# A change to a kernel

A Trainium2 kernel in raw Bass. Each change is traced through the code before it is run; then its result is given, and at the end why.

## The inputs

From the reference program:

~~~python
D_MODEL = 1024
BATCH = 1
SEQ = 512
DEPTH = 1
CHUNK = 64
MEM_LEN = 256
EPS = 1e-6
NEG = -1e30
FOX_HEAD_DIM = 64
D_FOX = 3 * D_MODEL // 4
FOX_HEADS = D_FOX // FOX_HEAD_DIM
Q_BLOCK = 128
D_S5 = 3 * D_MODEL // 4
S5_GROUP = 16
S5_GROUPS = D_S5 // S5_GROUP
S5_STATE = 64
D_MEM = D_MODEL // 2
MEM_HEADS = 4
MEM_HEAD_DIM = D_MEM // MEM_HEADS
N_BRANCH = 3
IN_SIZES = (D_FOX, D_FOX, D_FOX, FOX_HEADS, D_FOX,
            D_S5, D_S5,
            D_MEM, D_MEM,
            N_BRANCH * D_MODEL)
N_IN = sum(IN_SIZES)
DEPTH_2 = 2
HEAD_DIM = 64
A_Q_HEADS = 8
A_KV_HEADS = 2
B_GROUPS = ((128, 1), (512, 4), (2048, 16))
B_HEADS = 4
N_B = len(B_GROUPS)
D_FF = 4 * D_MODEL
GRID_W = 64
ROPE_THETA = 10000.0
A_Q_W = A_Q_HEADS * HEAD_DIM
A_KV_W = A_KV_HEADS * HEAD_DIM
B_W = B_HEADS * HEAD_DIM
IN_SIZES_2 = [A_Q_W, A_KV_W, A_KV_W] + [B_W] * (3 * N_B) + [D_MODEL, D_MODEL]
IN_W = sum(IN_SIZES_2)
IN_SPLITS = [int(v) for v in np.cumsum(IN_SIZES_2)[:-1]]
def setup_inputs(seed=0):
    out = dict(first_inputs(seed))
    for name, value in second_inputs(seed + 1).items():
        if name != "x":
            out[name + "_2"] = value
    return out
def setup_inputs(seed=0):
    import zlib
    import numpy as np
    out = dict(_drawn_inputs(seed))
    spreads = {}
    factors = {'g_norm': 8.0,
     'g_mem_norm': 8.0,
     'g_final': 2.84,
     'b_merge': 8.0,
     'lam_re': 64.0,
     'lam_im': 64.0,
     'log_step': 64.0,
     's5_b_re': 64.0,
     's5_b_im': 64.0,
     's5_c_re': 64.0,
     's5_c_im': 64.0,
     'b_glu': 8.0,
     'g_mix_2': 5.105,
     'q_norm_a_2': 8.0,
     'k_norm_a_2': 8.0,
     'q_norm_b_2': 8.0,
     'k_norm_b_2': 8.0}
    for name, (base, spread) in spreads.items():
        noise = np.random.default_rng([zlib.crc32(name.encode()), seed]).standard_normal(out[name].shape)
        drawn = base * np.exp(spread * noise) if base else spread * noise
        out[name] = __import__('jax').numpy.asarray(drawn.astype(out[name].dtype))
    for name, factor in factors.items():
        out[name] = (out[name] * factor).astype(out[name].dtype)
    return out
~~~

## The kernel

This version passes the check below. Parts that the changes do not touch are left out, as marked.

~~~python
import math
import numpy as np
import concourse.bass as bass
from concourse import mybir
F32 = mybir.dt.float32
F32R = mybir.dt.float32r
I32 = mybir.dt.int32
ALU = mybir.AluOpType
ACT = mybir.ActivationFunctionType
AX_X = mybir.AxisListType.X
P = 128
SEQ = 512
TT = SEQ // P
D = 1024
KD = D // P
# ... lines 16 to 30 left out
LAYERS = 2
A_H, HD, B_H = 8, 64, 4
# ... lines 33 to 44 left out
        self.sem = sem
        self.total = 0
class Stage:
    def __init__(self, K, entry, tensor_entry):
        self.K = K
        self.entry = {e: entry for e in K.seen}
# ... lines 51 to 58 left out
        def _(e):
            for sem, value in self.entry[name].values():
                if self.K.seen[name].get(sem.name, 0) < value:
                    self.K.seen[name][sem.name] = value
                    e.wait_ge(sem, value)
            f(e)
# ... lines 65 to 80 left out
        self.last = {}
        self.seen = {e: {} for e in ("sync", "tensor", "vector", "scalar")}
        self.rms_count = 0
# ... lines 84 to 86 left out
    def sig(self, name):
        if name not in self.signals:
            self.signals[name] = Signal(self.nc.alloc_semaphore(name))
        return self.signals[name]
    def link(self, engine, name, ins):
        s = self.sig(name)
        s.total += 1
        ins.then_inc(s.sem, 1)
        engine.wait_ge(s.sem, s.total)
    def stage(self, entry=None, tensor_entry=None):
        return Stage(self, dict(self.last if entry is None else entry), tensor_entry)
    def close(self, **last):
        for engine, signal in last.items():
            self.last[engine] = (signal.sem, signal.total)
# ... lines 101 to 117 left out
        split = [j for j in range(i, len(self.slabs)) if self.slabs[j][3]]
# ... lines 119 to 121 left out
    def weight_here(self, engine, key):
        if key[1] is None:
            self.slab_here(engine, key[0])
        else:
            engine.wait_ge(self.sig("half_split").sem, self.half_of[key[0]] + min(key[1] + 1, 2))
# ... lines 127 to 133 left out
    for i, (src, _, _, _) in enumerate(K.slabs):
        for turn in K.sync_turns.get(i, ()):
# ... lines 136 to 151 left out
    for i, (_, _, w, split) in enumerate(K.slabs):
# ... lines 153 to 170 left out
    K.first = {}
    def add(name, w, rows, col0, cols, split=True, part=None, pairs=False, width=SLAB_W):
# ... lines 173 to 191 left out
    K.ada_after = {}
    K.ada_slab = {}
# ... lines 194 to 199 left out
        last = len(K.slabs) - 1
        key = (last, 1) if K.slabs[last][3] else (last, None)
        K.ada_after[key] = len(K.slabs)
        K.ada_slab[len(K.slabs)] = (l, i)
        K.done[len(K.slabs)] = (K.sig("ada_scaled").sem, l * 24 + i + 1)
# ... lines 205 to 226 left out
        for b, (pw, rows) in enumerate((("w_proj_fox", 768), ("w_proj_s5", 768), ("w_proj_mem", 512))):
# ... lines 228 to 257 left out
        ins = K.nc.scalar.activation(w[:, k, :], w[:, k, :], ACT.Copy, scale=K.c_act[:, k:k + 1])
# ... lines 259 to 267 left out
def ada_sum(K, pe, slab):
# ... lines 269 to 273 left out
    for c in range(2):
        ins = K.nc.tensor.matmul(K.ps[:, 7, 2 * (n % 2) + c:2 * (n % 2) + c + 1], K.ada_acc[:, n % 2, c * P:(c + 1) * P],
                                 K.ones[:, 0:1], start=True, stop=True)
    ins.then_inc(K.sig("ada_summed").sem, 1)
def ada_take(K, e, slab):
    l, i = K.ada_slab[slab]
    n = l * 24 + i
# ... lines 281 to 287 stand in the diff
    after = after or {}
    N = len(tiles)
    final = {}
    for n, t in enumerate(tiles):
        for m in t:
            if m[5] is not None:
                final[m[5]] = n
                K.weight_used(m[5], made.sem, m0 + n + 1)
    ada = {}
    for key, n in final.items():
        if key in K.ada_after:
            ada.setdefault(max(n - 2, 0), []).append(K.ada_after[key])
    if ada and dve is None:
        raise ValueError("ada's slabs belong to stages in which VectorE takes the tiles")
    bufs = (7 if ada else 8) // banks
    both = act is not None and dve is not None
    on = [n for n in range(N) if act_on is None or act_on(n)]
    acted = lambda n: sum(1 for x in on if x <= n)
    def view(n):
        b = (n % bufs) * banks
        return ps[:, b:b + banks, :]
    with K.stage(entry, arriving[2] if arriving else tensor_entry) as block:
# ... lines 310 to 342 stand in the diff
            @block.scalar
            def _(e):
                j = 0
                for n in range(N):
                    if not both or n in on:
                        e.wait_ge(made.sem, m0 + n + 1)
                        if both and j >= act_lead:
                            e.wait_ge(taken.sem, t0 + on[j - act_lead] + 1)
                        act(e, n, view(n)).then_inc((between if both else taken).sem, 1)
                        j += 1
                    for s in ada.get(n, []):
                        ada_scale(K, e, s)
        if dve is not None:
            @block.vector
            def _(e):
                for n in range(N):
                    e.wait_ge(made.sem, m0 + n + 1)
                    if both:
                        e.wait_ge(between.sem, b0 + acted(n))
                    dve(e, n, view(n)).then_inc(taken.sem, 1)
                    for s in ada.get(n - 2, []):
                        ada_take(K, e, s)
                    for s in ada.get(n, []):
                        ada_add(K, e, s)
                for s in ada.get(N - 2, []) + ada.get(N - 1, []):
                    ada_take(K, e, s)
# ... lines 369 to 372 left out
        K.close(scalar=between)
    n_ada = sum(len(x) for x in ada.values())
    K.sig("ada_taken").total += n_ada
    K.close(tensor=made, vector=taken)
    if n_ada:
        K.close(ada=K.sig("ada_taken"))
class Stream:
    def __init__(self, K, tiles, banks, take, arriving=None, also=None):
        self.K, self.tiles, self.banks, self.take_one = K, tiles, banks, take
        self.arriving, self.also = arriving, also
        self.made, self.taken = K.sig("stream_made"), K.sig("stream_taken")
        self.m0, self.t0 = self.made.total, self.taken.total
        self.fed = self.took = 0
        self.seen = set()
        self.size = len(tiles[0])
        for n, t in enumerate(tiles):
            for m in t:
                K.weight_used(m[5], self.made.sem, self.m0 + n + 1)
        self.made.total += len(tiles)
        self.taken.total += len(tiles)
    def feed(self, pe, upto):
# ... lines 394 to 402 stand in the diff
                    pe.wait_ge(self.taken.sem, self.t0 + before[-1] + 1)
            if key not in self.seen:
                self.seen.add(key)
                K.weight_here(pe, key)
            out = K.ps[0:rows, self.banks[n], cols[0]:cols[1]]
            ins = K.nc.tensor.matmul(out, lhsT, rhs, start=start, stop=stop)
            if stop:
                ins.then_inc(self.made.sem, 1)
# ... lines 411 to 421 left out
def column_tiles(K, slab0, n_tiles, kt, rhs, n=SEQ, bank=0):
    out = []
    for m in range(n_tiles):
        s = slab0
        for _ in range(m // 2):
            s = K.next_slab(s)
        c = (m % 2) * P
        if K.slabs[s][3]:
            hi, lo = K.half(s, m % 2)
            rh, rl = rhs
# ... lines 432 to 438 left out
def token_tiles(K, slab, x):
    hi, lo = K.whole(slab)
    xh, xl = x
    out = []
    for t in range(TT):
        pairs = [p for k in range(KD) for p in ((xh[:, k, t * P:(t + 1) * P], hi[:, k, :]),
                                                (xl[:, k, t * P:(t + 1) * P], hi[:, k, :]),
# ... lines 446 to 457 stand in the diff
    rt = K.region(f"root{K.rms_count}", [P, 2, SEQ], 53248)
    tmp = K.region(f"normed{K.rms_count}", [P, 2, SEQ], 57344)
    root_, rstd = rt[:, 0, 0:n], rt[:, 1, 0:n]
    pair = isinstance(dst, tuple)
    ready, used, root, scaled, high, low = (K.sig(s) for s in (
# ... lines 463 to 490 stand in the diff
        @block.vector
# ... lines 492 to 504 stand in the diff
                if k >= 2 and pair:
                    e.wait_ge(low.sem, l0 + k - 1)
                out = tmp[:, k % 2, 0:n] if pair else dst[:, k, 0:n]
                v.scalar_tensor_tensor(out, src[:, k, 0:n], gain[:, k:k + 1], rstd,
                                       ALU.mult, ALU.mult).then_inc(scaled.sem, 1)
                if pair and k >= 1:
# ... lines 511 to 518 stand in the diff
    before = dict(K.last)
    K.close(scalar=root, vector=scaled)
    if pair:
# ... lines 522 to 527 stand in the diff
    names = ("scores_made", "max_made", "exp_made", "sum_inverted", "probs_made", "probs_turned", "turned_copied",
             "values_made", "values_copied")
    S, M, X, I, Q, T, C, V, N = (K.sig(s) for s in names)
    s0, mm0, x0, i0, q0, t0, c0, v0, n0 = (g.total for g in (S, M, X, I, Q, T, C, V, N))
    U = len(steps)
    wide = max(st["width"] for st in steps) > 512
# ... lines 534 to 597 left out
                            ins = nc.tensor.matmul(s_view(i, u, w)[:, w - P:w], K.ident_half, st["diagonal"],
                                                   start=False, stop=True)
# ... lines 600 to 711 left out
        def turn(pool):
            for i in range(U):
                normalised(pool, i)
# ... lines 715 to 721 left out
    K.close(tensor=V, scalar=C, vector=N)
def exact_exp(K, e, out, x, t, n, p):
    v = K.nc.vector
    step = lambda ins: K.link(e, "dve_step", ins)
# ... lines 726 to 739 left out
    step = lambda ins: K.link(e, "dve_step", ins)
# ... lines 741 to 746 left out
    nc, R = K.nc, K.region
# ... lines 748 to 777 left out
    tmp = R("rotated", [P, G6, NC5], 46720)
# ... lines 779 to 796 left out
    K.fox = dict(qA=qA, kA=kA, vS=vS, forget=forget, causal=causal)
    bb1, bb2 = B1, B2
    ps = K.ps
    loaded, ready, turned, acted = (K.sig(s) for s in ("s5_loaded", "s5_ready", "s5_turned", "s5_acted"))
    spread = K.sig("log_step_spread")
    with K.stage() as block:
        @block.scalar
        def _(e):
            e.dma_start(lamn[:, 0, 0:P5], T["lam_re"][0]).then_inc(loaded.sem, 16)
            e.dma_start(lamn[:, 0, P5:P], T["lam_re"][0]).then_inc(loaded.sem, 16)
            e.dma_start(lamn[:, 1, 0:P5], T["lam_im"][0]).then_inc(loaded.sem, 16)
            e.dma_start(lamn[:, 1, P5:P], T["lam_im"][0]).then_inc(loaded.sem, 16)
            e.dma_start(lscol[:, :], T["log_step"].rearrange("l g -> g l")).then_inc(loaded.sem, 16)
            e.dma_start(B1[0:P5, :, :], T["s5_b_re"][0].rearrange("g p h -> p g h")).then_inc(loaded.sem, 16)
            e.dma_start(B1[P5:P, :, :], T["s5_b_im"][0].rearrange("g p h -> p g h")).then_inc(loaded.sem, 16)
            e.dma_start(crow[:, :, 0:P5], T["s5_c_re"][0].rearrange("(t g) h p -> (g h) t p", t=6)
                        ).then_inc(loaded.sem, 16)
            e.dma_start(crow[:, :, P5:P], T["s5_c_im"][0].rearrange("(t g) h p -> (g h) t p", t=6)
                        ).then_inc(loaded.sem, 16)
    arriving = rms_stage(K, K.xT, SEQ, K.g_norm, K.hT)
    tiles = []
# ... lines 818 to 827 left out
    sq, sk, sv = K.scratch_q, K.scratch_k, K.scratch_v.rearrange("(t p) n -> p t n", p=P)
# ... lines 829 to 849 left out
        rows = staged[:, slot:slot + 2, :].rearrange("p a n -> p (a n)")
# ... lines 851 to 918 left out
        rows = K.scratch_f.rearrange("(o h) n -> o (h n)", o=1).broadcast_to([P, FOX_H * SEQ])
# ... lines 920 to 927 left out
    before = dict(K.last)
# ... lines 929 to 1226 left out
    K.close(vector=d_done, tensor=stream.made, scalar=gelu)
    arriving = (gelu, 0, {}, 1)
    tiles = []
# ... lines 1230 to 1238 left out
        K.link(e, "dve_step", v.scalar_tensor_tensor(th[n % 2], th[n % 2], 1.0, yP[:, n, :], ALU.add, ALU.mult))
# ... lines 1240 to 1242 left out
    tiles_stage(K, tiles, 1, act=glu_act, dve=glu_dve, arriving=arriving, act_lead=2)
    K.close(loads=qb)
# ... lines 1245 to 1247 left out
    nc, R = K.nc, K.region
    v = nc.vector
    xn = R("xn", [P, TT, D], 0)
    rows = R("rows", [P, 2, P], 24576)
# ... lines 1252 to 1254 left out
    at = {}
    r = 0
    for name, n in vec:
        at[name] = r
# ... lines 1259 to 1262 left out
        def _(sp):
            sp.dma_start(K.const[:, :], T["const_main"]).then_inc(ld.sem, 16)
            sp.dma_start(xn[:, :, :], T["x"][0].rearrange("(t p) d -> p t d", p=P)).then_inc(ld.sem, 16)
            for name, n in vec:
                a = T[name]
                a = a.rearrange("l (r n) -> (l r) n", n=P) if len(a.shape) == 2 else a.rearrange("(r n) -> r n", n=P)
                sp.dma_start(rows[at[name]:at[name] + n, 0, :], a).then_inc(ld.sem, 16)
            sp.dma_start(rows[0:96, 1, :], T["b_ada_2"].rearrange("l (r n) -> (l r) n", n=P)).then_inc(ld.sem, 16)
            sp.dma_start(K.b_forget[:, :], T["b_forget"].rearrange("l h -> h l")).then_inc(ld.sem, 16)
        @block.vector
        def _(e):
            v.memset(K.eps[:, :], EPS).then_inc(K.sig("eps_set").sem, 1)
    ld.total += 16 * (4 + len(vec))
    K.sig("eps_set").total += 1
    K.close(loads=ld, vector=K.sig("eps_set"))
    tiles = [[(0, P, 0, rows[0:n_rows, 0, :], None, None, True, True),
              (0, P, P, rows[0:96, 1, :], None, None, True, True)]]
# ... lines 1280 to 1285 left out
    tiles_stage(K, tiles, 1, dve=take)
    col = lambda name, n, off=0: K.cols[:, 0, at[name] + off:at[name] + off + n]
    K.g_norm, K.g_mem_norm, K.g_final = col("g_norm", 8), col("g_mem_norm", 8), col("g_final", 8)
    K.s5_d = col("s5_d", 6)
    K.g_mix = [col("g_mix_2", 8, 8 * l) for l in range(LAYERS)]
    K.g_mlp = [col("g_mlp_2", 8, 8 * l) for l in range(LAYERS)]
    K.c_col = col("c_2", 8)
    K.b_ada = [K.cols[:, 1, 48 * l:48 * l + 48] for l in range(LAYERS)]
# ... lines 1294 to 1296 left out
        def _(e):
            v.tensor_scalar(K.half_b_glu[:, :], col("b_glu", 6), 0.5, None, ALU.mult)
            v.tensor_scalar(K.half_b_merge[:, :], col("b_merge", 24), 0.5, None, ALU.mult).then_inc(ha.sem, 1)
        @block.scalar
        def _(e):
            nc.scalar.activation(K.c_act[:, :], K.c_col, ACT.Silu).then_inc(si.sem, 1)
    ha.total += 1
    si.total += 1
    K.close(vector=ha, scalar=si)
def fox_stages(K, T, away):
    nc, R = K.nc, K.region
# ... lines 1308 to 1311 left out
    K.ident_half = ident_half[:, :]
    K.sig("x_back").total += 16
    K.close(store=away, x_back=K.sig("x_back"))
# ... lines 1315 to 1317 left out
        def _(e):
            v.tensor_copy(causal_half[:, :], causal[:, :])
            v.tensor_copy(ident_half[:, :], K.ident).then_inc(halves.sem, 1)
    halves.total += 1
    K.close(halves=halves)
    probs = R("fox_probs", [P, 3, 2, SEQ], 61440)
    turned = R("fox_turned", [P, 2, 2, SEQ], 87552)
# ... lines 1325 to 1346 left out
        t0, t1 = tmp[:, n % 4, 0, :], tmp[:, n % 4, 1, :]
        K.link(e, "dve_step", v.scalar_tensor_tensor(t1, t0, 1.0, ps[:, 0, :], ALU.add, ALU.mult))
        return v.scalar_tensor_tensor(y[:, n, :], y[:, n, :], 0.5, t1, ALU.mult, ALU.mult)
    tiles_stage(K, column_tiles(K, K.first[slab], n_tiles, KD, K.hT), 1, act=act, dve=dve)
def mem_stages(K, T):
    nc, R = K.nc, K.region
# ... lines 1353 to 1357 left out
    tiles = column_tiles(K, K.first["mk"], 4, KD, memT, n=MEM)
# ... lines 1359 to 1372 left out
    tiles_stage(K, tiles, 1, dve=dve)
    probs = R("mem_probs", [P, 3, 2, MEM], 40960)
    turned = R("mem_turned", [P, 2, 2, MEM], 49152)
# ... lines 1376 to 1389 left out
    tiles = []
    for mp in range(n_pairs):
        for b, (src, kt) in enumerate(branches):
# ... lines 1393 to 1409 left out
        t0, t1 = tmp[:, n % 4, 0, :], tmp[:, n % 4, 1, :]
        if b == 0:
            return v.scalar_tensor_tensor(merged[:, m, :], t0, 1.0, ps[:, 1, :], ALU.add, ALU.mult)
        K.link(e, "dve_step", v.scalar_tensor_tensor(t1, t0, 1.0, ps[:, 1, :], ALU.add, ALU.mult))
# ... lines 1414 to 1417 left out
        K.link(e, "dve_step", v.tensor_copy(parts[0][:, m, :], merged[:, m, :]))
        return v.tensor_tensor(parts[1][:, m, :], merged[:, m, :], parts[0][:, m, :].bitcast(F32), ALU.subtract)
    tiles_stage(K, merge_tiles(K, branches, 4, names), 2, act=act, dve=dve)
def block_one(K, T):
# ... lines 1422 to 1431 left out
        def _(e):
            e.dma_start(away, K.y_s5[:, :, :]).then_inc(sv.sem, 16)
            e.dma_start(K.xT[:, :, :], K.scratch_x.rearrange("(t p) n -> p t n", p=P)).then_inc(K.sig("x_back").sem, 16)
# ... lines 1435 to 1440 left out
        def _(e):
            e.dma_start(memn[:, :, :], T["mem"][0].rearrange("(t p) d -> p t d", p=P)).then_inc(ml.sem, 16)
            e.dma_start(K.y_s5[:, :, :], away).then_inc(sr.sem, 16)
# ... lines 1444 to 1453 left out
    K.close(back=sr)
    merged = R("merged", [P, KD, SEQ], 0)
    tmp = R("merge_tmp", [P, 4, 2, SEQ], 16384)
# ... lines 1457 to 1473 stand in the diff
    v = nc.vector
    TC = R(f"TC{l}", [P, 8, TT, HD], 4096)
    TS = R(f"TS{l}", [P, 8, TT, HD], 4096 + 8192)
    tok = R(f"tok{l}", [P, 9, TT, SLAB_W], 22528)
# ... lines 1478 to 1482 left out
    rl, td = K.sig("rope_loaded"), K.sig("rope_tables")
    r0 = rl.total
    before = dict(K.last)
    with K.stage() as block:
        @block.vector
        def _(e):
            e.wait_ge(rl.sem, r0 + 16 * 9)
            for i in range(8):
# ... lines 1491 to 1495 left out
                for lo in range(0, HD, 2 * half):
                    for x, y in ((lo, lo + half), (lo + half, lo)):
                        gs = gn[:, i, y:y + half].unsqueeze(1).broadcast_to([P, TT, half])
                        ins = v.scalar_tensor_tensor(TS[:, i, :, x:x + half], rope[:, a + 1, :, x:x + half], sc, gs,
# ... lines 1500 to 1504 left out
    first = K.first[f"qkv{l}"]
# ... lines 1506 to 1513 left out
    for i in range(12):
        K.weight_used((first + i, 2), MA.sem, b["qkv_made"] + i + 1)
    with K.stage(before, arriving[2]) as block:
        @block.tensor
        def _(pe):
            for i in range(12):
                if i >= 4:
                    if n_before(i - 3):
                        pe.wait_ge(SC.sem, b["qkv_scaled"] + n_before(i - 3))
                    vt = v_before(i - 3) + (1 if i - 4 >= 2 else 0)
# ... lines 1524 to 1535 stand in the diff
        @block.scalar
        def _(e):
            for i in range(12):
# ... lines 1539 to 1593 left out
def turn_stage(K, turn, stream, paces):
    nc, ps = K.nc, K.ps
    made, acted, taken = (K.sig(s) for s in ("turn_made", "turn_acted", "turn_taken"))
    m0, a0, t0 = made.total, acted.total, taken.total
# ... lines 1598 to 1600 left out
    with K.stage(tensor_entry={}) as block:
# ... lines 1602 to 1618 left out
        def _(e):
            e.wait_ge(K.sig("x_spilled").sem, K.sig("x_spilled").total)
            stream.take(e, paces[0])
            for n in range(len(turn)):
                if n < ACTED:
                    e.wait_ge(made.sem, m0 + n + 1)
                    nc.scalar.activation(turn[n][1], ps[:, n % BUFS, :], ACT.Copy).then_inc(acted.sem, 1)
                stream.take(e, paces[n + 1])
        @block.vector
        def _(e):
            for n in range(ACTED, len(turn)):
                e.wait_ge(made.sem, m0 + n + 1)
                nc.vector.tensor_copy(turn[n][1], ps[:, n % BUFS, :]).then_inc(taken.sem, 1)
    made.total += len(turn)
# ... lines 1633 to 1652 stand in the diff
                        ).then_inc(rl.sem, 16)
            src = [T["q_norm_a_2"][l:l + 1, :], T["k_norm_a_2"][l:l + 1, :]]
            for gi in range(3):
# ... lines 1656 to 1664 stand in the diff
        def _(e):
            e.dma_start(sx, K.xT[:, :, :]).then_inc(xs.sem, 16)
    xs.total += 16
    qkv_stage(K, l, rope, gn, arriving)
# ... lines 1669 to 1683 left out
    turn = []
# ... lines 1685 to 1694 left out
    turned = R(f"turned_a{l}", [P, 2, 2, SEQ], 76800)
# ... lines 1696 to 1701 left out
        def _(e):
            e.dma_start(mask[:, :, :], T["const_mask"].bitcast(mybir.dt.bfloat16).rearrange("p (t n) -> p t n", t=TT)
                        ).then_inc(ml.sem, 16)
# ... lines 1705 to 1721 left out
    turned = [R(f"turned_b{k}{l}", [P, 2, 768], at) for k, at in enumerate((0, 76800))]
    steps = []
    for h in range(B_H // 2):
        for i in range(TT):
            def scores(u, c, n, h=h, i=i):
                rows = slice(u * HD, (u + 1) * HD)
# ... lines 1728 to 1730 left out
            def bias(u, i=i):
# ... lines 1732 to 1735 left out
            steps.append(dict(width=768, chunks=[(0, 256), (256, 256), (SEQ, P), (SEQ + P, P)], scores=scores,
                              bias=bias, diagonal=None, values=values, place=place, whole=whole, apart=True,
# ... lines 1738 to 1742 left out
    split = (R(f"mixed_high{l}", [P, KD, SEQ], 10240, F32R), R(f"mixed_low{l}", [P, KD, SEQ], 65536, F32R))
# ... lines 1744 to 1756 left out
    before, xb, mt = dict(K.last), K.sig("x_back"), K.sig("tile_taken")
    gated = mt.total
    tiles_stage(K, tiles, 2, dve=mix_dve)
    with K.stage(before) as block:
        @block.scalar
        def _(e):
            e.wait_ge(mt.sem, gated + 4)
            e.dma_start(K.xT[:, :, :], sx).then_inc(xb.sem, 16)
    xb.total += 16
    K.close(x_back=xb)
# ... lines 1767 to 1778 stand in the diff
    for what, q in FF_ORDER:
        if what == 2:
            after[len(tiles)] = ended[q]
        for c in range(4):
# ... lines 1783 to 1790 left out
    def ff_dve(e, n, ps):
        what, q, m, j = place[n]
        if what == 2:
            x = residual(m, ps, ada[:, 40:48])
# ... lines 1795 to 1801 stand in the diff
        K.link(e, "dve_step", v.tensor_copy(hi, sq))
        return v.tensor_tensor(lo, sq, hi.bitcast(F32), ALU.subtract)
    tiles_stage(K, tiles, 1, act=ff_act, dve=ff_dve, act_on=lambda n: place[n][0] == 1, after=after,
                arriving=arriving)
# ... lines 1806 to 1819 left out
        def _(sp):
            for j in range(TT):
                sp.dma_start(out[0].rearrange("(i j) d -> i j d", j=4)[:, j, :], K.xo[:, j, :]).then_inc(st.sem, 16)
            sp.wait_ge(st.sem, 16 * TT)
def build(nc, T, out):
    K = Kit(nc)
    K.const = nc.alloc_sbuf_tensor("const", [P, 3 * P + 64], F32)
    K.ident, K.ones, K.swap = (K.const[:, i * P:(i + 1) * P] for i in range(3))
    K.counts = K.const[:, 3 * P:3 * P + 64]
    K.cols = nc.alloc_sbuf_tensor("cols", [P, 2, P], F32)
    K.eps = nc.alloc_sbuf_tensor("eps", [P, 1], F32)
    K.one = K.ones[:, 0:1]
    K.b_forget = nc.alloc_sbuf_tensor("b_forget_col", [FOX_H, 1], F32)
    K.half_b_glu = nc.alloc_sbuf_tensor("half_b_glu", [P, 6], F32)
    K.half_b_merge = nc.alloc_sbuf_tensor("half_b_merge", [P, 24], F32)
# ... lines 1835 to 1841 stand in the diff
    K.negmax = nc.alloc_sbuf_tensor("negmax", [P, 4, 2], F32)
    K.rowmax = nc.alloc_sbuf_tensor("rowmax", [P, 4, 2], F32)
    K.xT = nc.alloc_sbuf_tensor("xT", [P, KD, SEQ], F32)
    K.hT = tuple(nc.alloc_sbuf_tensor(f"hT_{x}", [P, KD, SEQ], F32R) for x in ("high", "low"))
# ... lines 1846 to 1852 left out
    K.scratch_q = nc.dram_tensor("scratch_q", (768, SEQ), F32, kind="Internal").ap()
    K.scratch_k = nc.dram_tensor("scratch_k", (768, SEQ), F32, kind="Internal").ap()
    K.scratch_v = nc.dram_tensor("scratch_v", (SEQ, 768), F32, kind="Internal").ap()
    K.scratch_f = nc.dram_tensor("scratch_f", (FOX_H, SEQ), F32, kind="Internal").ap()
    K.scratch_y = nc.dram_tensor("scratch_y", (768, SEQ), F32, kind="Internal").ap()
    def region(name, shape, offset, dtype=F32):
        return nc.alloc_sbuf_tensor_at(name, shape, dtype, offset=base + offset)
# ... lines 1860 to 1869 left out
        def _(sp):
            load_weights(K, sp)
        @block.gpsimd
        def _(pool):
            split_weights(K, pool)
# ... lines 1875 to 1923 left out
~~~

## The check

Each version is built for the chip and then run in the instruction-level simulator with its race detector on. The run must end, and the outputs must be finite and agree with the reference within bounds. A version can fail by a data race, a semaphore race, a deadlock, NaN or inf, wrong values, a read of memory that it has not written, or a refusal by the build. The simulator fills memory that was never written with NaN and refuses most reads of bytes that still belong to an earlier tile.

## Change 1, to the kernel above

~~~diff
--- before.py
+++ after.py
@@ -281,7 +281,8 @@
     e.wait_ge(K.sig("ada_summed").sem, n + 1)
     K.nc.vector.tensor_tensor(K.ada[:, l, 2 * i:2 * i + 2], K.ps[:, 7, 2 * (n % 2):2 * (n % 2) + 2],
                               K.b_ada[l][:, 2 * i:2 * i + 2], ALU.add).then_inc(K.sig("ada_taken").sem, 1)
-def tiles_stage(K, tiles, banks, act=None, dve=None, act_on=None, after=None, entry=None, arriving=None, tensor_entry=None, act_lead=4):
+def tiles_stage(K, tiles, banks, act=None, dve=None, act_on=None, after=None, entry=None, arriving=None, tensor_entry=None, act_lead=4,
+                also=None):
     nc, ps = K.nc, K.ps
     made, taken, between = (K.sig(s) for s in ("tile_made", "tile_taken", "act_to_dve"))
     m0, t0, b0 = made.total, taken.total, between.total
@@ -310,33 +311,48 @@
         @block.tensor
         def _(pe):
             seen = set()
+            def product(n, j):
+                bank, rows, cols, lhsT, rhs, key, start, stop = tiles[n][j]
+                out = view(n)
+                if key is not None and key not in seen:
+                    seen.add(key)
+                    K.weight_here(pe, key)
+                if rhs is None:
+                    return nc.tensor.transpose(out[0:rows, bank, cols:cols + lhsT.shape[0]], lhsT,
+                                               K.ident[0:lhsT.shape[0], 0:lhsT.shape[0]])
+                return nc.tensor.matmul(out[0:rows, bank, cols[0]:cols[1]], lhsT, rhs, start=start, stop=stop)
+            first = 0
+            if arriving is not None:
+                first = 2
+                size = len(tiles[0])
+                per = 1 if tiles[0][0][5][1] is None else 3
+                for j in range(0, size, per):
+                    pe.wait_ge(arriving[0].sem, arriving[1] + max(j // per + 1, arriving[3]))
+                    for n in range(2):
+                        for x in range(j, j + per):
+                            ins = product(n, x)
+                        if j + per == size:
+                            ins.then_inc(made.sem, 1)
             for n, t in enumerate(tiles):
+                if n < first:
+                    continue
                 if n >= bufs:
                     pe.wait_ge(taken.sem, t0 + n - bufs + 1)
                 if n in after:
                     pe.wait_ge(taken.sem, t0 + after[n] + 1)
-                out = view(n)
-                for j, (bank, rows, cols, lhsT, rhs, key, start, stop) in enumerate(t):
-                    if n == 0 and arriving is not None and (key[1] is None or j % 3 == 0):
-                        k = j if key[1] is None else j // 3
-                        pe.wait_ge(arriving[0].sem, arriving[1] + max(k + 1, arriving[3]))
-                    if key is not None and key not in seen:
-                        seen.add(key)
-                        K.weight_here(pe, key)
-                    if rhs is None:
-                        ins = nc.tensor.transpose(out[0:rows, bank, cols:cols + lhsT.shape[0]], lhsT,
-                                                  K.ident[0:lhsT.shape[0], 0:lhsT.shape[0]])
-                    else:
-                        ins = nc.tensor.matmul(out[0:rows, bank, cols[0]:cols[1]], lhsT, rhs, start=start, stop=stop)
+                for j in range(len(t)):
+                    ins = product(n, j)
                 ins.then_inc(made.sem, 1)
                 for s in ada.get(n - 2, []):
                     ada_sum(K, pe, s)
             for s in ada.get(N - 2, []) + ada.get(N - 1, []):
                 ada_sum(K, pe, s)
-        if act is None and ada:
+        if act is None and (ada or also is not None):
             @block.scalar
             def _(e):
                 for n in range(N):
+                    if also is not None:
+                        also(e, n)
                     for s in ada.get(n, []):
                         ada_scale(K, e, s)
         if act is not None:
@@ -394,9 +410,12 @@
         K = self.K
         while self.fed < upto:
             n, j = divmod(self.fed, self.size)
+            if self.arriving is not None and n < 2:
+                k, x = divmod(self.fed, 6)
+                n, j = x // 3, 3 * k + x % 3
+                if x == 0:
+                    pe.wait_ge(self.arriving[0].sem, self.arriving[1] + k + 1)
             _, rows, cols, lhsT, rhs, key, start, stop = self.tiles[n][j]
-            if n == 0 and j % 3 == 0 and self.arriving is not None:
-                pe.wait_ge(self.arriving[0].sem, self.arriving[1] + j // 3 + 1)
             if j == 0:
                 before = [m for m in range(n) if self.banks[m] == self.banks[n]]
                 if before:
@@ -446,12 +465,15 @@
                                                 (xh[:, k, t * P:(t + 1) * P], lo[:, k, :]))]
         out.append(products(0, P, (0, SLAB_W), pairs, (slab, 2)))
     return out
-def add_square(K, e, x, first, sq):
-    if first:
+def add_square(K, e, x, n, sq):
+    if n == 0:
         return K.nc.vector.tensor_tensor(K.sums, x, x, ALU.mult)
-    K.link(e, "dve_step", K.nc.vector.tensor_tensor(sq, x, x, ALU.mult))
+    ins = K.nc.vector.tensor_tensor(sq, x, x, ALU.mult)
+    if n == KD - 1:
+        return ins
+    K.link(e, "dve_step", ins)
     return K.nc.vector.tensor_tensor(K.sums, K.sums, sq, ALU.add)
-def rms_stage(K, src, n, gain, dst, shift=None, summed=False):
+def rms_stage(K, src, n, gain, dst):
     nc, v = K.nc, K.nc.vector
     K.rms_count += 1
     sq = K.region(f"sq{K.rms_count}", [P, 2, SEQ], 49152)
@@ -463,28 +485,25 @@
         "square_ready", "square_used", "root_ready", "norm_scaled", "norm_high", "norm_low"))
     r0, u0, o0, s0, h0, l0 = ready.total, used.total, root.total, scaled.total, high.total, low.total
     with K.stage() as block:
-        KS = 1 if summed else KD
         @block.scalar
         def _(e):
-            for k in range(0 if summed else KD):
+            for k in range(KD):
                 if k >= 2:
                     e.wait_ge(used.sem, u0 + k - 1)
                 nc.scalar.activation(sq[:, k % 2, 0:n], src[:, k, 0:n], ACT.Square).then_inc(ready.sem, 1)
-            e.wait_ge(used.sem, u0 + KS)
+            e.wait_ge(used.sem, u0 + KD)
             nc.scalar.activation(root_, K.ps[:, 0, 0:n], ACT.Sqrt, bias=K.eps[:, 0:1],
                                  scale=1.0 / D).then_inc(root.sem, 1)
             if pair:
                 for k in range(KD):
                     e.wait_ge(scaled.sem, s0 + k + 1)
-                    nc.scalar.activation(dst[0][:, k, 0:n], tmp[:, k % 2, 0:n], ACT.Identity,
-                                         bias=0.0 if shift is None else shift[:, k:k + 1]).then_inc(high.sem, 1)
+                    nc.scalar.activation(dst[0][:, k, 0:n], tmp[:, k % 2, 0:n], ACT.Copy).then_inc(high.sem, 1)
         @block.tensor
         def _(pe):
-            for k in range(KS):
-                if not summed:
-                    pe.wait_ge(ready.sem, r0 + k + 1)
-                nc.tensor.matmul(K.ps[:, 0, 0:n], K.ones, K.sums[:, 0:n] if summed else sq[:, k % 2, 0:n],
-                                 start=(k == 0), stop=(k == KS - 1)).then_inc(used.sem, 1)
+            for k in range(KD):
+                pe.wait_ge(ready.sem, r0 + k + 1)
+                nc.tensor.matmul(K.ps[:, 0, 0:n], K.ones, sq[:, k % 2, 0:n],
+                                 start=(k == 0), stop=(k == KD - 1)).then_inc(used.sem, 1)
             if pair:
                 for _ in range(9):
                     nc.tensor.matmul(K.ps[:, 1, 0:3 * P], K.ident, K.const[:, 0:3 * P], start=True, stop=True)
@@ -492,13 +511,8 @@
         def _(e):
             def low_part(k):
                 e.wait_ge(high.sem, h0 + k + 1)
-                h = dst[0][:, k, 0:n].bitcast(F32)
-                if shift is None:
-                    x = v.tensor_tensor(dst[1][:, k, 0:n], tmp[:, k % 2, 0:n], h, ALU.subtract)
-                else:
-                    x = v.scalar_tensor_tensor(dst[1][:, k, 0:n], tmp[:, k % 2, 0:n], shift[:, k:k + 1], h, ALU.add,
-                                               ALU.subtract)
-                x.then_inc(low.sem, 1)
+                v.tensor_tensor(dst[1][:, k, 0:n], tmp[:, k % 2, 0:n], dst[0][:, k, 0:n].bitcast(F32), ALU.subtract
+                                ).then_inc(low.sem, 1)
             e.wait_ge(root.sem, o0 + 1)
             K.link(e, "dve_step", v.reciprocal(rstd, root_))
             for k in range(KD):
@@ -511,8 +525,8 @@
                     low_part(k - 1)
             if pair:
                 low_part(KD - 1)
-    ready.total += 0 if summed else KD
-    used.total += KS
+    ready.total += KD
+    used.total += KD
     root.total += 1
     scaled.total += KD
     K.close(tensor=used)
@@ -522,6 +536,134 @@
         high.total += KD
         low.total += KD
         K.close(scalar=high, vector=low)
+    return low, l0, before, 1
+def norm_stage(K, src, gain, dst, shift, sums, last, twice=None):
+    nc, v, ps = K.nc, K.nc.vector, K.ps
+    K.rms_count += 1
+    c = K.rms_count
+    diag = K.region(f"diagonals{c}", [P, 2, TT, P], 49152)
+    wide = K.region(f"rstd{c}", [P, 2, SEQ], 53248)
+    tmp = K.region(f"normed{c}", [P, 2, SEQ], 57344)
+    nar = K.narrow
+    turned, root, diagonal, spread, copied, scaled, high, low = (K.sig(s) for s in (
+        "sums_turned", "root_ready", "diagonal_made", "rstd_spread", "rstd_copied", "norm_scaled", "norm_high",
+        "norm_low"))
+    t0, o0, d0, w0, c0, s0, h0, l0 = (g.total for g in (turned, root, diagonal, spread, copied, scaled, high, low))
+    tiles, outer = K.sig("tile_taken"), K.sig("outer_normed")
+    bank_of = lambda j: ps[:, 7 - j, :]
+    with K.stage({}) as block:
+        @block.scalar
+        def _(e):
+            nc.scalar.activation(nar[:, 6, 0:1], K.eps[:, 0:1], ACT.Sqrt)
+    with K.stage(tensor_entry={}) as block:
+        @block.tensor
+        def _(pe):
+            pe.wait_ge(tiles.sem, tiles.total)
+            def turn(bank, a, b):
+                for t in range(TT):
+                    x = slice(t * P, (t + 1) * P)
+                    nc.tensor.matmul(ps[:, bank, t:t + 1], a[:, x], K.ones[:, 0:1], start=True, stop=False)
+                    ins = nc.tensor.matmul(ps[:, bank, t:t + 1], b[:, x], K.ones[:, 0:1], start=False, stop=True)
+                ins.then_inc(turned.sem, 1)
+            if twice is not None:
+                squared, summed = twice[0]
+                pe.wait_ge(summed.sem, summed.total)
+                pe.wait_ge(squared.sem, squared.total - 1)
+                turn(3, twice[3], twice[4])
+                pe.wait_ge(squared.sem, squared.total)
+            turn(5, sums, last)
+            def warm(n):
+                for _ in range(n):
+                    nc.tensor.matmul(ps[:, 1, 0:3 * P], K.ident, K.const[:, 0:3 * P], start=True, stop=True)
+            warm(2 if twice is None else 4)
+            pe.wait_ge(diagonal.sem, d0 + 1)
+            for j in range(2):
+                nc.tensor.matmul(bank_of(j), K.ones, diag[:, 0], start=True, stop=True).then_inc(spread.sem, 1)
+            if twice is not None:
+                nc.tensor.matmul(ps[:, 4, :], K.ones, diag[:, 1], start=True, stop=True).then_inc(spread.sem, 1)
+            warm(3)
+        @block.scalar
+        def _(e):
+            if twice is not None:
+                e.wait_ge(turned.sem, t0 + 1)
+                nc.scalar.activation(nar[:, 0, :], ps[:, 3, 0:TT], ACT.Sqrt, bias=K.eps[:, 0:1], scale=1.0 / D
+                                     ).then_inc(root.sem, 1)
+                e.wait_ge(scaled.sem, s0 + 1)
+                nc.scalar.activation(nar[:, 3, :], nar[:, 2, :], ACT.Sqrt, bias=K.eps[:, 0:1], scale=1.0 / D
+                                     ).then_inc(root.sem, 1)
+            else:
+                e.wait_ge(turned.sem, t0 + 1)
+                nc.scalar.activation(nar[:, 3, :], ps[:, 5, 0:TT], ACT.Sqrt, bias=K.eps[:, 0:1], scale=1.0 / D
+                                     ).then_inc(root.sem, 1)
+            n = 0 if twice is None else 1
+            def round_up(k):
+                e.wait_ge(scaled.sem, s0 + n + k + 1)
+                nc.scalar.activation(dst[0][:, k, :], tmp[:, k % 2, :], ACT.Identity, bias=shift[:, k:k + 1]
+                                     ).then_inc(high.sem, 1)
+            e.wait_ge(spread.sem, w0 + 2)
+            nc.scalar.activation(wide[:, 0, :], bank_of(1), ACT.Copy).then_inc(copied.sem, 1)
+            for k in range(KD):
+                round_up(k)
+                if k == 1 and twice is not None:
+                    e.wait_ge(spread.sem, w0 + 3)
+                    nc.scalar.activation(wide[:, 1, :], ps[:, 4, :], ACT.Copy).then_inc(copied.sem, 1)
+        @block.vector
+        def _(e):
+            step = lambda ins: K.link(e, "dve_step", ins)
+            def diagonals(j, x):
+                return v.tensor_tensor(diag[:, j], K.ident.unsqueeze(1).broadcast_to([P, TT, P]),
+                                       x.unsqueeze(2).broadcast_to([P, TT, P]), ALU.mult)
+            n = 0
+            e.wait_ge(root.sem, o0 + 1)
+            if twice is not None:
+                step(v.reciprocal(nar[:, 1, :], nar[:, 0, :]))
+                e.wait_ge(turned.sem, t0 + 2)
+                step(v.tensor_tensor(nar[:, 2, :], ps[:, 5, 0:TT], nar[:, 1, :], ALU.mult))
+                v.tensor_tensor(nar[:, 2, :], nar[:, 2, :], nar[:, 1, :], ALU.mult).then_inc(scaled.sem, 1)
+                diagonals(1, nar[:, 1, :])
+                e.wait_ge(root.sem, o0 + 2)
+                step(v.reciprocal(nar[:, 4, :], nar[:, 3, :]))
+                step(v.tensor_tensor(nar[:, 4, :], nar[:, 4, :], nar[:, 1, :], ALU.mult))
+                n = 1
+            else:
+                step(v.reciprocal(nar[:, 4, :], nar[:, 3, :]))
+            diagonals(0, nar[:, 4, :]).then_inc(diagonal.sem, 1)
+            def low_part(k):
+                e.wait_ge(high.sem, h0 + k + 1)
+                v.scalar_tensor_tensor(dst[1][:, k, :], tmp[:, k % 2, :], shift[:, k:k + 1], dst[0][:, k, :].bitcast(F32),
+                                       ALU.add, ALU.subtract).then_inc(low.sem, 1)
+            e.wait_ge(spread.sem, w0 + 1)
+            for k in range(KD):
+                if k == 2:
+                    e.wait_ge(copied.sem, c0 + 1)
+                if k >= 2:
+                    e.wait_ge(low.sem, l0 + k - 1)
+                v.scalar_tensor_tensor(tmp[:, k % 2, :], src[:, k, :], gain[:, k:k + 1],
+                                       wide[:, 0, :] if k >= 2 else bank_of(0), ALU.mult, ALU.mult).then_inc(scaled.sem, 1)
+                if k >= 1:
+                    low_part(k - 1)
+            low_part(KD - 1)
+            if twice is not None:
+                e.wait_ge(copied.sem, c0 + 2)
+                for k in range(KD):
+                    ins = v.scalar_tensor_tensor(twice[2][:, k, :], src[:, k, :], twice[1][:, k:k + 1], wide[:, 1, :],
+                                                 ALU.mult, ALU.mult)
+                ins.then_inc(outer.sem, 1)
+    n = 0 if twice is None else 1
+    turned.total += 1 + n
+    root.total += 1 + n
+    diagonal.total += 1
+    spread.total += 2 + n
+    copied.total += 1 + n
+    scaled.total += KD + n
+    high.total += KD
+    low.total += KD
+    K.close(tensor=spread)
+    before = dict(K.last)
+    K.close(scalar=high, vector=low)
+    if twice is not None:
+        outer.total += 1
+        K.close(vector=outer)
     return low, l0, before, 1
 def attention_stage(K, steps, probs, turned, first_slab, stream=None, paces=None):
     nc, ps = K.nc, K.ps
@@ -1457,17 +1599,34 @@
     split = (R("merged_high", [P, KD, SEQ], 32768, F32R), R("merged_low", [P, KD, SEQ], 49152, F32R))
     merge_stage(K, [(K.y_fox, 6), (K.y_s5, 6), (K.y_mem, 4)],
                 lambda mp, b: (K.first[f"merge{mp}{b}g"], K.first[f"merge{mp}{b}p"]), K.half_b_merge, merged, tmp, split)
-    K.sums = R("squares_summed", [P, SEQ], 97664)[:, :]
+    rope_loads(K, T, 0)
+    sums = [R(f"squares_summed{x}", [P, SEQ], 24576 + 2048 * x)[:, :] for x in range(2)]
     xq = R("x_by_residue", [P, KD, SEQ], 0)
-    square = R("square", [P, 1, SEQ], 65536)
+    square = R("square", [P, 2, 2, SEQ], 16384)
+    added, squared, summed = K.sig("tile_taken"), K.sig("outer_squared"), K.sig("outer_summed")
+    added0 = added.total
     def out_dve(e, n, ps):
+        if 2 <= n:
+            e.wait_ge(squared.sem, 2 * n)
+            for x in range(2):
+                a = square[:, 0, x, :] if n == 2 else sums[x]
+                ins = v.tensor_tensor(sums[x], a, square[:, (n - 1) % 2, x, :], ALU.add)
+            ins.then_inc(summed.sem, 1)
         by_residue = lambda a: a.rearrange("p (i j) -> p j i", j=4)
-        K.link(e, "dve_step", v.scalar_tensor_tensor(
+        return v.scalar_tensor_tensor(
             xq[:, n, :].rearrange("p (j i) -> p j i", j=4), by_residue(ps[:, 0, :]), 0.5, by_residue(K.xT[:, n, :]),
-            ALU.mult, ALU.add))
-        return add_square(K, e, xq[:, n, :], n == 0, square[:, 0, :])
-    tiles_stage(K, column_tiles(K, K.first["out"], KD, KD, split), 1, dve=out_dve)
-    rms_stage(K, xq, SEQ, K.g_final, K.xT, summed=True)
+            ALU.mult, ALU.add)
+    def out_squares(e, n):
+        e.wait_ge(added.sem, added0 + n + 1)
+        if n >= 2:
+            e.wait_ge(summed.sem, n - 1)
+        nc.scalar.activation(square[:, n % 2, 0, :], xq[:, n, :], ACT.Square).then_inc(squared.sem, 1)
+        nc.scalar.activation(square[:, n % 2, 1, :], xq[:, n, :], ACT.Square, scale=K.g_final[:, n:n + 1]
+                             ).then_inc(squared.sem, 1)
+    tiles_stage(K, column_tiles(K, K.first["out"], KD, KD, split), 1, dve=out_dve, also=out_squares)
+    squared.total += 2 * KD
+    summed.total += KD - 2
+    K.outer = (xq, (squared, summed), sums, [square[:, (KD - 1) % 2, x, :] for x in range(2)])
 QK = {0: 0, 1: 0, 2: 1, 3: 2, 4: 3, 6: 4, 7: 5, 9: 6, 10: 7}
 def qkv_stage(K, l, rope, gn, arriving):
     nc, R = K.nc, K.region
@@ -1524,12 +1683,16 @@
                     if vt:
                         pe.wait_ge(VT.sem, b["qkv_v_taken"] + vt)
                 K.weight_here(pe, (first + i, 2))
-                for t, tile in enumerate(token_tiles(K, first + i, K.hT)):
+                tiles = token_tiles(K, first + i, K.hT)
+                order = [(t, j) for t in range(TT) for j in range(3 * KD)]
+                if i == 0:
+                    order = [(t + u, 3 * k + x) for u in range(2) for k in range(KD) for t in (0, 2) for x in range(3)]
+                for t, j in order:
                     out = K.ps[:, (i % 4) * 2 + t // 2, (t % 2) * SLAB_W:(t % 2 + 1) * SLAB_W]
-                    for j, (_, _, _, lhsT, rhs, _, start, stop) in enumerate(tile):
-                        if i == 0 and t == 0 and j % 3 == 0:
-                            pe.wait_ge(arriving[0].sem, arriving[1] + j // 3 + 1)
-                        ins = nc.tensor.matmul(out, lhsT, rhs, start=start, stop=stop)
+                    _, _, _, lhsT, rhs, _, start, stop = tiles[t][j]
+                    if i == 0 and t == 0 and j % 3 == 0:
+                        pe.wait_ge(arriving[0].sem, arriving[1] + j // 3 + 1)
+                    ins = nc.tensor.matmul(out, lhsT, rhs, start=start, stop=stop)
                 ins.then_inc(MA.sem, 1)
         def psv(i, n):
             return K.ps[:, (i % 4) * 2:(i % 4) * 2 + 2, :].rearrange("p b (u n) -> p (b u) n", u=2)[:, :, 0:n]
@@ -1633,20 +1796,11 @@
     acted.total += ACTED
     taken.total += len(turn) - ACTED
     K.close(tensor=made, scalar=acted, vector=taken)
-def layer(K, T, l):
-    nc, R = K.nc, K.region
-    v = nc.vector
-    gains = K.gains
-    ada = K.ada[:, l, :]
-    ga, rl = K.sig("gains_ready"), K.sig("rope_loaded")
-    rope = R(f"rope{l}", [P, 4, TT, HD], 0)
-    gn = R(f"gn{l}", [P, 8, HD], 20480)
+def rope_loads(K, T, l):
+    rl = K.sig("rope_loaded")
+    rope, gn = K.region(f"rope{l}", [P, 4, TT, HD], 78848), K.region(f"gn{l}", [P, 8, HD], 76800)
+    K.rope = rope, gn
     with K.stage() as block:
-        @block.vector
-        def _(e):
-            for i, (at, g) in enumerate(((8, K.g_mix[l]), (32, K.g_mlp[l]))):
-                v.scalar_tensor_tensor(gains[:, i, :], ada[:, at:at + 8], 1.0, g, ALU.add, ALU.mult)
-            v.tensor_scalar(gains[:, 2, :], ada[:, 16:24], 0.5, None, ALU.mult).then_inc(ga.sem, 1)
         @block.scalar
         def _(e):
             e.dma_start(rope[:, :, :, :], T["const_rope"].rearrange("p (a t d) -> p a t d", a=4, t=TT)
@@ -1656,9 +1810,32 @@
                 src += [T["q_norm_b_2"][l, gi:gi + 1, :], T["k_norm_b_2"][l, gi:gi + 1, :]]
             for i, a in enumerate(src):
                 e.dma_start(gn[:, i, :], a.broadcast_to([P, HD])).then_inc(rl.sem, 16)
+def layer(K, T, l):
+    nc, R = K.nc, K.region
+    v = nc.vector
+    gains = K.gains
+    ada = K.ada[:, l, :]
+    ga = K.sig("gains_ready")
+    rope, gn = K.rope
+    with K.stage() as block:
+        @block.vector
+        def _(e):
+            for i, (at, g) in enumerate(((8, K.g_mix[l]), (32, K.g_mlp[l]))):
+                v.scalar_tensor_tensor(gains[:, i, :], ada[:, at:at + 8], 1.0, g, ALU.add, ALU.mult)
+            if l == 0:
+                K.link(e, "gains_ready", v.tensor_scalar(gains[:, 2, :], ada[:, 16:24], 0.5, None, ALU.mult))
+                v.tensor_tensor(gains[:, 3, :], gains[:, 0, :], K.g_final, ALU.mult).then_inc(ga.sem, 1)
+            else:
+                v.tensor_scalar(gains[:, 2, :], ada[:, 16:24], 0.5, None, ALU.mult).then_inc(ga.sem, 1)
     ga.total += 1
-    K.close(vector=ga)
-    arriving = rms_stage(K, K.xT, SEQ, gains[:, 0, :], K.hT, shift=ada[:, 0:8], summed=l > 0)
+    if l == 0:
+        K.close(vector=ga)
+        xq, squared, sums, last = K.outer
+        arriving = norm_stage(K, xq, gains[:, 3, :], K.hT, ada[:, 0:8], sums[1], last[1],
+                              (squared, K.g_final, K.xT, sums[0], last[0]))
+    else:
+        K.close(gains=ga)
+        arriving = norm_stage(K, K.xT, gains[:, 0, :], K.hT, ada[:, 0:8], K.sums, K.square_last)
     sx, xs = K.scratch_x.rearrange("(t p) n -> p t n", p=P), K.sig("x_spilled")
     with K.stage() as block:
         @block.scalar
@@ -1767,12 +1944,15 @@
     def residual(m, ps, gate):
         return v.scalar_tensor_tensor(K.xT[:, m, :], ps[:, 0, :], gate[:, m:m + 1], K.xT[:, m, :], ALU.mult, ALU.add)
     K.sums = R(f"squares_summed{l}", [P, SEQ], 97664)[:, :]
-    square = R(f"squared{l}", [P, 2, SEQ], 81920)
+    square = R(f"squared{l}", [P, 2, SEQ], 84992)
+    K.square_last = square[:, 0, :]
     def out_dve(e, n, ps):
         K.link(e, "dve_step", residual(n, ps, gains[:, 2, :]))
-        return add_square(K, e, K.xT[:, n, :], n == 0, square[:, 0, :])
+        return add_square(K, e, K.xT[:, n, :], n, square[:, 0, :])
     tiles_stage(K, column_tiles(K, K.first[f"out{l}"], KD, KD, split), 1, dve=out_dve, arriving=(mt, gated, before, 5))
-    arriving = rms_stage(K, K.xT, SEQ, gains[:, 1, :], K.hT, shift=ada[:, 24:32], summed=True)
+    arriving = norm_stage(K, K.xT, gains[:, 1, :], K.hT, ada[:, 24:32], K.sums, K.square_last)
+    if l + 1 < LAYERS:
+        rope_loads(K, T, l + 1)
     hid = [R(f"hidden_{x}{l}", [P, 2, KD, SEQ], i * 32768, F32R) for i, x in enumerate(("high", "low"))]
     rel = R(f"relu{l}", [P, 4, SEQ], 65536)
     tiles, place, after, ended, made = [], [], {}, {}, 0
@@ -1795,7 +1975,7 @@
             if q < 3 or l == LAYERS - 1:
                 return x
             K.link(e, "dve_step", x)
-            return add_square(K, e, K.xT[:, m, :], m == 0, square[:, 0, :])
+            return add_square(K, e, K.xT[:, m, :], m, square[:, 0, :])
         sq, r = square[:, j % 2, :], rel[:, j % 4, :]
         hi, lo = (h[:, q % 2, m, :] for h in hid)
         K.link(e, "dve_step", v.tensor_tensor(sq, r, r, ALU.mult))
@@ -1835,7 +2015,8 @@
     K.c_act = nc.alloc_sbuf_tensor("c_act", [P, KD], F32)
     K.ada = nc.alloc_sbuf_tensor("ada", [P, LAYERS, 48], F32)
     K.ada_acc = nc.alloc_sbuf_tensor("ada_acc", [P, 2, SLAB_W], F32)
-    K.gains = nc.alloc_sbuf_tensor("gains", [P, 3, KD], F32)
+    K.gains = nc.alloc_sbuf_tensor("gains", [P, 4, KD], F32)
+    K.narrow = nc.alloc_sbuf_tensor("narrow", [P, 7, TT], F32)
     K.rowsum = nc.alloc_sbuf_tensor("rowsum", [P, 4, 2], F32)
     K.rowrec = nc.alloc_sbuf_tensor("rowrec", [P, 4, 2], F32)
     K.small = nc.alloc_sbuf_tensor("small", [P, 2, 4, 16], F32)
~~~

### Trace

1. The hunks, in order:
 - `tiles_stage` gains `also`. With `arriving`, tiles 0 and 1 interleave per k in two bank views.
 - `Stream.feed` interleaves its first two tiles, six products per k.
 - `add_square` leaves the square of n = 7 unsummed.
 - `rms_stage` loses `summed` and `shift`.
 - New `norm_stage` uses banks 1, 3, 4, 5, 6, 7, regions at 49152, 53248 and 57344, and `K.narrow`.
 - Block one's out stage gets `sums` at 24576, `square` at 16384 and signals `outer_squared` and `outer_summed`.
 - `qkv_stage` interleaves slab 0.
 - `rope_loads` moves `rope` to 78848 and `gn` to 76800.
 - `layer` uses the new functions and a fourth gain row; `squared{l}` moves to 84992.
 - `gains` grows by 32 bytes and `narrow` adds 112.

2. `tiles_stage`, first two tiles. With split slabs, for k = 0 PE waits `arriving[1] + max(1, arriving[3])`, then issues three products to tile 0 and three to tile 1; at k = 7 each tile's last product increments `made`, tile 0 first. With `banks` 1 the views are banks 0 and 1, so each bank has one open group. For `out{l}` the floor is 5. The mix stage uses two banks per tile, and with four buffers mix tile 4 holds banks 0 and 1 together; taken 5 frees both. Tile 1 therefore has the condition that tile 0 has. Skipping n < 2 also skips `ada_sum` for keys -2 and -1, which do not exist, and `after` starts later than 2.

3. `Stream.feed`. For size 24, fed 0..47 gives k = 0..7; fed 44 is tile 0, j = 23, and fed 47 is tile 1, j = 23. Could both tiles share a bank, or a taker expect tile 0 at 24 products? `banks` and `take` stand in lines left out, so this stays undecided.

4. Out stage, handshake. Scalar n waits `added0 + n + 1`, and from n = 2 `summed >= n - 1`. Vector n waits `squared >= 2 * n`.
 - n = 2: vector needs 4, from scalar tiles 0 and 1, neither of which waits on `summed`. It adds slots 0 and 1, making `summed` 1.
 - n = 3: it needs 6. Scalar tile 2 needed `summed` 1 and taken 3, both issued before. It adds slot 0.
 - n = 7: it needs 14 and adds tile 6 from slot 0. Scalar tile 7 needs `summed` 6, given just then, and writes slot 1.
 The six increments match `KD - 2`. The last square is slot 1, which `(KD - 1) % 2` selects. No cycle.

5. Do the new buffers land on live bytes? `square` is 8192 bytes, 16384..24576, and `sums` reaches 28672. All lie in `merge_tmp` (16384..32768), whose users are done by the stage's entry waits. `xq` covers 0..16384, the bytes of `merged`. The split inputs begin at 32768. Clear.

6. `norm_stage`, PE side. `tensor_entry={}` removes the ordinary waits. `pe.wait_ge(tiles.sem, tiles.total)` orders all tile readers before banks 1, 3 and 5 are rewritten. Bank 7 may still be read by `ada_take`, which can follow the last `taken`. PE writes bank 7 only after `diagonal >= d0 + 1`, and Vector issues the diagonal after its takes and its entry wait on `ada_taken`. That closes bank 7. For block one PE also waits `summed.total`, then `squared.total - 1` for `last[0]`, then the full count for `last[1]`.
 `tiles.total` read inside the closure is the current value, as `turn_stage` already reads `x_spilled.total` this way.

7. `turn`. For each t, two N = 1 matmuls open and close column t. The Trainium skill's PSUM page says `first_mm` clears the bits of the whole bank but not its data; the earlier columns are complete, so they survive. The output is the sum per token on partitions. `diag[p,t,q] = ident * x[p,t]` under `K.ones` returns x[q,t] at column t*128+q, the token order of `src`. The moving view has four times 128 elements and the output 512; the counts agree.

8. Scalar and Vector in the double case.
 - Bank 3 gives nar 0, then reciprocal nar 1.
 - Vector waits turned 2, reads one PSUM operand, and forms m * r1 * r1. Scalar waits `s0 + 1`.
 - nar 4 becomes r2 * r1. With `gains[:, 3] = gains[:, 0] * g_final` this is the second norm of `xq * g_final * r1`. Algebra holds, `eps` included.
 - Each dependent small vector step passes through `K.link`, or through the scalar's wait and `root`. The first diagonal has no increment, but the second one on the same FIFO engine carries it.

9. Main loop. k = 0 and 1 read bank 7; k = 2 waits `copied` 1 and `low` 1, so slot 0 is free; k = 7 waits `low` 6. Scalar waits `s0 + n + k + 1`, which the extra `scaled` increment offsets. `high` 8 and `low` 8 follow. Bank 6 is copied before round 0 and bank 4 before round 2, so `low` 8 covers every PSUM reader. `qkv_stage` waits `low` 1..8 in slab 0 before slab 1 touches bank 2, and FF waits 8 before tile 2. Each counter's total matches: turned 2, root 2, spread 3, copied 2, scaled 9 in the double case.

10. Does the outer output race with other `K.xT` users? The spill stage's entry waits `vector=outer`. `TC` at 4096 overwrites `xq`, but only after `outer`, on Vector itself. Scalar's reads of `xq` ended at `squared` 16, before PE could produce the second `turned`.

11. `qkv_stage` slab 0: u = 0 runs t = 0 and 2 (banks 0 and 1), then u = 1 runs t = 1 and 3. Each bank's groups are consecutive, and the last product is t = 3, j = 23. The wait at t = 0 precedes t = 2 for each k.

12. `add_square`: n = 6 is summed before `taken`; n = 7 writes only `square`, which `turn` adds. In FF the q = 3 rows are last, so slot 0 is not reused.

13. `rope_loads`: 76800..82944, below `squared` at 84992. Nine transfers match `16 * 9`. Layer 1's load enters after PE finished `mixed_low` (65536..81920). Whether `qkv_stage` places an output in those bytes is not printed.

14. `gains_ready`: in layer 0 the link takes the total to 1, the last increment to 2, and `ga.total += 1` agrees. For l = 1 `gains=ga` enters the waits.

15. Names. Block one allocates `squares_summed0` and `squares_summed1`; `layer` allocates `f"squares_summed{l}"` for l = 0 and 1. The strings coincide, with different offsets (24576 and 26624 against 97664). Elsewhere names are made unique, even by `rms_count`. Would `alloc_sbuf_tensor_at` refuse a repeat? The Trainium skill does not say, and no printed line settles it. This is the one open path to a refusal.

16. No printed count, bank or byte range fails. The riskiest new access is PE's write of bank 7 without entry waits, closed by `pe.wait_ge(diagonal.sem, d0 + 1)`. The repeated names come first among the residual risks, then the stream's hidden banks and takes. The forecast is a pass, with real doubt over the names.

Verdict before the run: it passes the check (chance of passing: 60 in 100).

### Result

The version passed the check. It also gave the right result on a Trainium2 chip.

## Why change 1 passed

A near version failed with a data race:

~~~text
PsumBankConflict: PSUM bank conflict (core 0): Activation READ(ps) and the earlier PE WRITE(ps) both use PSUM bank 5, partitions 0-31, and nothing orders them: the earlier instruction is PE instruction #3052 and engine Activation is only synchronized with PE instructions through #3044.
Prior Instruction I-6112 :  PE Matmult out=[dt.float32@ps_set+2563:[[4096, 128], [1, 1]]] in=[dt.float32@const_set+128:[[448, 128], [1, 1]], dt.float32@square_5723_set+1920:[[2048, 128], [1, 128]]] start_tensor_calc=False stop_tensor_calc=True tile_size=(128, 128) tile_position=(0, 0)  update:S[sums_turned]++1
[cut]
~~~

From that version to this one:

~~~diff
--- before.py
+++ after.py
@@ -560,9 +560,9 @@
         def _(pe):
             pe.wait_ge(tiles.sem, tiles.total)
-            def turn(col, a, b):
+            def turn(bank, a, b):
                 for t in range(TT):
                     x = slice(t * P, (t + 1) * P)
-                    nc.tensor.matmul(ps[:, 5, col + t:col + t + 1], a[:, x], K.ones[:, 0:1], start=True, stop=False)
-                    ins = nc.tensor.matmul(ps[:, 5, col + t:col + t + 1], b[:, x], K.ones[:, 0:1], start=False, stop=True)
+                    nc.tensor.matmul(ps[:, bank, t:t + 1], a[:, x], K.ones[:, 0:1], start=True, stop=False)
+                    ins = nc.tensor.matmul(ps[:, bank, t:t + 1], b[:, x], K.ones[:, 0:1], start=False, stop=True)
                 ins.then_inc(turned.sem, 1)
             if twice is not None:
@@ -570,7 +570,7 @@
                 pe.wait_ge(summed.sem, summed.total)
                 pe.wait_ge(squared.sem, squared.total - 1)
-                turn(TT, twice[3], twice[4])
+                turn(3, twice[3], twice[4])
                 pe.wait_ge(squared.sem, squared.total)
-            turn(0, sums, last)
+            turn(5, sums, last)
             def warm(n):
                 for _ in range(n):
@@ -587,5 +587,5 @@
             if twice is not None:
                 e.wait_ge(turned.sem, t0 + 1)
-                nc.scalar.activation(nar[:, 0, :], ps[:, 5, TT:2 * TT], ACT.Sqrt, bias=K.eps[:, 0:1], scale=1.0 / D
+                nc.scalar.activation(nar[:, 0, :], ps[:, 3, 0:TT], ACT.Sqrt, bias=K.eps[:, 0:1], scale=1.0 / D
                                      ).then_inc(root.sem, 1)
                 e.wait_ge(scaled.sem, s0 + 1)
~~~

The place most easily broken is the double norm's first Scalar read. After `e.wait_ge(turned.sem, t0 + 1)` Scalar reads the first `turn`'s sums, while PE needs only `squared.total` to start the second `turn`. Nothing makes PE wait for that read. The banks keep them apart: `turn(3, twice[3], twice[4])` with Scalar reading `ps[:, 3, 0:TT]`, then `turn(5, sums, last)`. Vector reads bank 5 only at `t0 + 2`.

The near version put both turns in bank 5, at columns 4..7 and 0..3. Its message names the PE write at offset 2563, which is 5*512 + 3, so bank 5, column 3. Its input offset 1920 is 1536 + 384: square slot 1, x = 1, t = 3, the last matmul of `turn(0, sums, last)`. That is #3052; Scalar was synchronised through #3044, eight matmuls or exactly one `turn` earlier. The read's own text is cut. By the code it is likely `ps[:, 5, TT:2 * TT]`.

The deciding rule is in the Trainium skill's PSUM page and in the message: order engines by bank and quadrant, not by address. Disjoint columns do not help.

The trace in hindsight. Step 6 recorded the two turns and their waits, and step 8 that "Bank 3 gives nar 0", but neither set Scalar's bank 3 read beside PE's bank 5 writes. The separation that decides the case is thus noted and never tested; step 16 names bank 7 as the riskiest access instead.

The pass settles step 15's doubt: the repeated `squares_summed` names are accepted. It also leaves no fault in step 3's stream order or step 13's rope bytes under this check. Step 3 rested on left-out lines, as did step 12's claim that the q = 3 rows are last and step 2's claim that `after` starts later than 2, since `FF_ORDER` is not printed.

To carry over. When a helper writes several small PSUM results that another engine reads after the first signal, check that the later writes go to a different bank or wait for that read; different columns of one bank are not enough.
